# A change to a kernel

A Trainium2 kernel in raw Bass. Each change is traced through the code before it is run; then its result is given, and at the end why.

## The inputs

From the reference program:

~~~python
D_MODEL = 1024
BATCH = 1
SEQ = 128
DEPTH = 2
DEC_BATCH = 1
DEC_SEQ = 256
PAST_LEN = 128
GRID_W = 64
D_CONV = 512
CONV_K = 31
N_HEADS = 8
QK_NOPE = 64
QK_ROPE = 32
QK_DIM = QK_NOPE + QK_ROPE
V_DIM = 64
Q_LORA = 256
KV_LORA = 128
N_GROUPS = 4
EXPERTS_PER_GROUP = 4
N_EXPERTS = N_GROUPS * EXPERTS_PER_GROUP
TOP_K_IN_GROUP = 2
D_EXPERT = 256
ROPE_BASE = 10000.0
Q_BLOCK = 128
EPS = 1e-6
IN_W = 2 * D_CONV + Q_LORA + KV_LORA + QK_ROPE + 2 * D_MODEL
kernel_name = 'hybrid_conv_mla_hmoe_diffusion_step'
~~~

The reference program's inputs, by name, type and shape:

~~~text
x_prompt: float32 [1, 128, 1024]
x_sample: float32 [1, 256, 1024]
cache_ckv: float32 [1, 2, 128, 128]
cache_krope: float32 [1, 2, 128, 32]
c: float32 [1, 1024]
c_ctx: float32 [1024]
w_ada: float32 [2, 1024, 6144]
b_ada: float32 [2, 6144]
norm1: float32 [2, 1024]
w_in: float32 [2, 1024, 3488]
q_lora_norm: float32 [2, 256]
w_uq: float32 [2, 256, 768]
kv_lora_norm: float32 [2, 128]
w_ukv: float32 [2, 128, 1024]
q_norm: float32 [2, 96]
k_norm: float32 [2, 96]
w_o: float32 [2, 512, 1024]
conv_dw: float32 [2, 31, 512]
conv_dw_b: float32 [2, 512]
conv_ln_g: float32 [2, 512]
conv_ln_b: float32 [2, 512]
w_pw2: float32 [2, 512, 1024]
w_out: float32 [2, 1024, 1024]
norm2: float32 [2, 1024]
w_group: float32 [2, 1024, 4]
b_group: float32 [2, 4]
w_expert: float32 [2, 1024, 16]
b_expert: float32 [2, 16]
w1: float32 [2, 16, 1024, 256]
w3: float32 [2, 16, 1024, 256]
w2: float32 [2, 16, 256, 1024]
~~~

## The kernel

This version passes the check below. Parts that the changes do not touch are left out, as marked.

~~~python
from contextlib import ExitStack
import numpy as np
import concourse.bass as bass
from concourse import mybir
F32 = mybir.dt.float32
I32 = mybir.dt.int32
F32R = mybir.dt.float32r
ALU = mybir.AluOpType
ACT = mybir.ActivationFunctionType
AX_X = mybir.AxisListType.X
P = 128
LAYERS = 2
D = 1024
KD = D // P
CTX, LAT, PAST = 128, 256, 128
TOK = CTX + LAT
TT = TOK // P
KEYS = TOK + PAST
KT = KEYS // P
GRID_W = 64
DC = 512
KC = DC // P
TAPS = 31
HALF = TAPS // 2
H, NOPE, ROPE, VD = 8, 64, 32, 64
QK = NOPE + ROPE
NF = ROPE // 4
QL, KVL = 256, 128
LAT_W = QL + KVL + ROPE
SMALL = 328
GROUPS, EPG = 4, 4
EXPERTS = GROUPS * EPG
FE = 256
EPS = 1e-6
U_CTX = HALF
U_LAT = HALF + CTX + HALF
U_W = U_LAT + LAT + HALF
Z_W = U_W - 2 * HALF
Z_LAT = CTX + HALF
UNIT = 2048
SLOTS = 6
ADA_UNITS = 6 * D * KD // UNIT
ADA_FIRST = 2 * D * KD // UNIT
ADA_COLS = UNIT // KD
ADA_HEAD = 4
NEXT_LAST = 2
def pre_stream():
    ada = iter(range(ADA_FIRST, ADA_UNITS))
    out = [("lat", 0), ("lat", 1)] + [("ada", next(ada)) for _ in range(ADA_HEAD)]
    for c in range(KC):
        out += [("glu", c), ("ada", next(ada))]
    out += [("uq", 0), ("ukv", 0)]
    for c in range(KD):
        out += [("gate", c), ("ada", next(ada))]
    nxt = iter(range(ADA_FIRST))
    for name in ("wo", "pw2"):
        for c in range(2):
            out += [(name, c), ("next", next(nxt))]
    for c in range(4):
        out.append(("wout", c))
        if c < 4 - NEXT_LAST:
            out.append(("next", next(nxt)))
    return out + [("next", n) for n in nxt]
PRE = pre_stream()
PRE_AT = {e: n for n, e in enumerate(PRE)}
PRE_UNITS = len(PRE)
GROUP_UNITS = 3 * EPG
SPLIT = [e for e in PRE if e[0] in ("lat", "glu", "gate", "wo", "pw2", "wout")]
SPLIT_AT = {e: n for n, e in enumerate(SPLIT)}
PRE_SPLITS = len(SPLIT)
EARLY_SPLITS = SPLIT_AT[("wo", 0)]
MOE_PLACES = 4
def place_of(n):
    if SPLIT_AT[("gate", 0)] <= n < EARLY_SPLITS:
        return (n - SPLIT_AT[("gate", 0)]) % 2
    return (n - EARLY_SPLITS) % 3 if n >= EARLY_SPLITS else n % 3
GROUP = [("up", 0, 0), ("up", 0, 1), ("up", 1, 0), ("up", 1, 1), ("down", 0, 0), ("up", 2, 0), ("up", 2, 1),
         ("down", 1, 0), ("up", 3, 0), ("up", 3, 1), ("down", 2, 0), ("down", 3, 0)]
GROUP_AT = {e: n for n, e in enumerate(GROUP)}
_FIELDS = [("b_ada", 48), ("norm1", KD), ("norm2", KD), ("dw", KC * TAPS), ("dw_b", KC), ("ln_g", KC),
# ... lines 81 to 83 left out
FIELD = {}
NPAR = 0
# ... lines 86 to 88 left out
NR = GROUPS + EXPERTS
C_ID, C_ONE, C_TRI, C_SLOT, C_SEL, C_ROPE, C_ORD, C_ADA = 0, 128, 256, 384, 512, 514, 514 + 64, 514 + 68
NCONST = C_ADA + 16
CONV_TMP = 2 * KD - 3
CONV_GLU = [0, 8, 8, 10]
CONV_GATES = [12, 6, 6, 6, 6, 6, 6, 9]
AHEAD = 3
EXPERT_STEPS = [("split", 3), ("split", 4), ("places", 0), ("gate", 0), ("split", 5), ("turn", 0), ("split", 6),
                ("gate", 1), ("split", 7), ("split", 8), ("turn", 1), ("split", 9), ("gate", 2), ("split", 10),
                ("turn", 2), ("split", 11), ("gate", 3), ("split", 12), ("turn", 3), ("split", 13), ("gather", 0),
                ("split", 14), ("sum", 0), ("sum", 1), ("gather", 1)]
BACK_BANKS = (6, 4, 0, 1, 7, 5, 6, 4)
def group_steps(last):
    return [(kind, n) for kind, n in EXPERT_STEPS
            if not (last and (kind == "gather" or kind == "split" and n >= GROUP_UNITS))]
def adas_after(kind, c):
    n = PRE_AT[(kind, c)] + 1
    out = []
    while n < PRE_UNITS and PRE[n][0] in ("ada", "next"):
        out.append(PRE[n])
        n += 1
    return out
LATT_AFTER = 2
def pre_jobs():
    jobs = []
    def add(name, index, taker, bank=None):
        if bank is None:
            bank = add.next
            add.next = (add.next + 1) % add.banks
        jobs.append((name, index, bank, taker))
    turning = []
    def add_ada(entry):
        if turning:
            add("adaT", turning.pop(), "dve")
        if entry is not None:
            add("ada", entry, "dve")
            turning.append(entry)
    add.next, add.banks = 0, 8
    add("ss", 0, "act")
    for e in adas_after("lat", 1):
        add_ada(e)
    for t in range(TT):
        add("lat", t, "dve")
    for c in range(KC):
        add("glu_a", c, "dve")
        add("glu_b", c, "act")
        for e in adas_after("glu", c):
            add_ada(e)
        if c == LATT_AFTER:
            for n in range(3):
                add("latT", n, "dve")
    for j in range(2 * TT):
        add("q", j, "act")
    for t in range(KT):
        add("k", t, "act")
        add("v", t, "act")
    for c in range(KD):
        add("gate", 2 * c, "act")
        add("gate", 2 * c + 1, "act")
        for e in adas_after("gate", c):
            add_ada(e)
    add_ada(None)
    add("mean", 0, "dve")
    for h in range(H):
        add("qT", h, "act")
    add("var", 0, "act")
    for h in range(H):
        add("kT", h, "act")
    add.next, add.banks = 0, 5
    for i in range(H * TT + 2):
        if i < H * TT:
            add("s", i, "act")
        if i >= 2:
            add("pT", i - 2, "dve" if i % 2 == 0 else "act")
    for t in range(TT):
        add("o", t, "dve", 5 + t)
    add.next, add.banks = 0, 8
    for c in range(4):
        add("oT", c, "dve")
    for name, units, per in (("wo", 2, 4), ("pw2", 2, 4), ("wout", 4, 2)):
        for n in range(units):
            for c in range(per):
                add(name, n * per + c, "dve")
            if (name, n) != ("wout", 3):
                for e in adas_after(name, n):
                    add_ada(e)
    add_ada(None)
    add("ss", 1, "act")
    for e in adas_after("wout", 3):
        add_ada(e)
    add_ada(None)
# ... lines 180 to 184 left out
JOBS = pre_jobs()
JOB = {(n, i): k for k, (n, i, _, _) in enumerate(JOBS)}
FULL_JOBS = [j for j in JOBS if j[0] != "o"]
FULL = {(n, i): k for k, (n, i, _, _) in enumerate(FULL_JOBS)}
TAKEN = {}
# ... lines 190 to 192 left out
JOB_ADA = {e: n for n, e in enumerate(i for name, i, _, _ in JOBS if name == "ada")}
ADA_ORDER = list(JOB_ADA)
N_TAKEN = {who: sum(j[3] == who for j in JOBS) for who in ("act", "dve")}
def build(nc, wfirst, wpre, wmoe, x0, cond, par_in, const_in, x_out, ckv_out, kr_out):
    ctx = ExitStack()
    with ctx:
        def sem(name):
            return ctx.enter_context(nc.semaphore(name))
        def up32(n):
            return (n + 31) // 32 * 32
        where = [up32(nc.sbuf_base)]
        names = set()
        def place(name, n, dt=F32, at=None):
            assert name not in names
            names.add(name)
            if at is None:
                at = region(n)
            return nc.alloc_sbuf_tensor_at(name, [P, n], dt, offset=at)[:, :]
        def region(n):
            at = where[0]
            where[0] = up32(at + 4 * n)
            return at
        def v3(a, c):
            return a.rearrange("p (c n) -> p c n", c=c)
# ... lines 217 to 231 left out
        rounds, before = counts[0:1, 0:LAYERS], counts[0:1, LAYERS:2 * LAYERS + 1]
        h_hi = v3(place("h_hi", KD * TOK, F32R), KD)
        h_lo = v3(place("h_lo", KD * TOK, F32R), KD)
# ... lines 235 to 290 left out
        def sm(n):
            at[0] += n
            return small[:, at[0] - n:at[0]]
# ... lines 294 to 324 left out
        ps = ctx.enter_context(nc.psum_tensor("ps", [P, 8, 512], F32))
# ... lines 326 to 332 left out
        def pf(name):
            a, b = FIELD[name]
            return par[:, a:b]
        route_w = pf("route_w").rearrange("p (c n) -> p c n", c=KD)
        dw = pf("dw").rearrange("p (c n) -> p c n", c=KC)
        def slot(s, n=1):
            return ring[:, s * UNIT:(s + n) * UNIT]
# ... lines 340 to 355 left out
        split_used = sem("split_used")
# ... lines 357 to 368 left out
        psum_full = sem("psum_full")
# ... lines 370 to 373 left out
        h_ready = sem("h_ready")
# ... lines 375 to 411 left out
        def pre_slot(n):
            return (ADA_FIRST + n) % SLOTS
        def landed16(eng, l, done):
            return eng.snap(l * (16 * (PRE_UNITS // SLOTS)) + done * (16 * (GROUP_UNITS // SLOTS)))
        def turns_in(n):
            return 16 * ((ADA_FIRST + n) // SLOTS + 1)
        def settle(eng):
            eng.sem_inc(settled, 1)
        def rounds_before(eng, l):
            settle(eng)
            return eng.value_load(before[0:1, bass.ts(l, 1)], min_val=0, max_val=3 * GROUPS * LAYERS)
        def passes(eng, l):
            settle(eng)
            return eng.value_load(rounds[0:1, bass.ts(l, 1)], min_val=1, max_val=3)
        def wait_full(eng, l, name, index=0):
            eng.wait_ge(psum_full, l * len(FULL_JOBS) + (FULL[(name, index)] + 1))
        def wait_taken(eng, l, name, index=0):
            who, n = TAKEN[(name, index)]
            eng.wait_ge(taken[who], l * N_TAKEN[who] + (n + 1))
        def ps_of(name, index=0):
            return ps[:, JOBS[JOB[(name, index)]][2], :]
        def splits_before(eng, l, done):
            return eng.snap(l * PRE_SPLITS + done * GROUP_UNITS)
        def wait_made(eng, base, n):
            eng.wait_ge(split_lo, base + (n + 2))
        def make_hi(eng, base, use16, n):
            at = PRE_AT[SPLIT[n]]
            eng.wait_ge(w_landed[pre_slot(at)], use16 + turns_in(at))
            earlier = [m for m in range(EARLY_SPLITS if n >= EARLY_SPLITS else 0, n) if place_of(m) == place_of(n)]
            if earlier:
                eng.wait_ge(split_used, base + (earlier[-1] + 1))
            nc.scalar.activation(w_hi[place_of(n)], slot(pre_slot(at)), ACT.Copy).then_inc(split_hi, 1)
        def make_lo(eng, base, n):
            eng.wait_ge(split_hi, base + (n + 1))
            nc.vector.tensor_tensor(w_lo[place_of(n)], slot(pre_slot(PRE_AT[SPLIT[n]])),
                                    w_hi[place_of(n)].bitcast(F32), ALU.subtract).then_inc(split_lo, 1)
        def lower(out, whole, leading):
            return nc.vector.tensor_tensor(out, whole, leading.bitcast(F32), ALU.subtract)
# ... lines 450 to 476 left out
                def experts(i, g, layers_first=False):
                    split_base = splits_before(sp, l, i)
                    if layers_first:
                        sp.wait_ge(raw_used, raw_base + (ADA_FIRST + n_raw))
                        settle(sp)
                    for m in range(GROUP_UNITS):
                        back = 0 if layers_first and m < SLOTS else m - SLOTS + 1
                        sp.wait_ge(split_lo, split_base + (PRE_SPLITS + back + 1))
                        sp.dma_start(slot(pre_slot(m)), wmoe[l, g, m]).then_inc(w_landed[pre_slot(m)], 16)
# ... lines 486 to 530 left out
        def _(pe):
            mm = nc.tensor.matmul
            held = []
            def first(ins):
                if held:
                    ins.then_inc(held.pop(0), 1)
                return ins
            def transposes(out, srcs):
                for n, src in enumerate(srcs):
                    m = nc.tensor.transpose(out[:, n * P:(n + 1) * P], src, ident)
                    if n == 0 and len(srcs) > 1:
                        first(m)
                return m
            def product(out, lhs, rhs):
                n = len(lhs)
                for i in range(n):
                    m = mm(out, lhs[i], rhs[i], start=(i == 0), stop=(i == n - 1))
                    if i == 0 and n > 1:
                        first(m)
                return m
            def split_product(out, lhs, rhs, start=True, stop=True, await_chunk=None):
                n = len(lhs)
                for i, ((lh, ll), (rh, rl)) in enumerate(zip(lhs, rhs)):
                    if await_chunk is not None:
                        await_chunk(i)
                    for j, (a, b) in enumerate(((lh, rh), (lh, rl), (ll, rh))):
                        m = mm(out, a, b, start=(start and i == 0 and j == 0), stop=(stop and i == n - 1 and j == 2))
                        if i == 0 and j == 0:
                            first(m)
                return m
            def ada_rows_of(w, out):
                w = v3(w, KD)
                for c in range(2):
                    for j in range(4):
                        m = mm(out[32 * j:32 * j + 32, 0:ADA_COLS], condp[:, 2 * j + c, :], w[:, 2 * j + c, :],
                               start=(c == 0), stop=(c == 1))
                        if c == 0 and j == 0:
                            first(m)
                return m
            def ada_columns(out, place):
                for c in range(2):
                    m = mm(out[:, 2 * c:2 * c + 2], ada_rows[:, place, c * P:(c + 1) * P], sel, start=True, stop=True)
                    if c == 0:
                        first(m)
                return m
            pe.wait_ge(loaded, 32)
            pe.wait_ge(condp_ready, 1)
            for n in range(ADA_FIRST + 1):
# ... lines 579 to 583 left out
                if n:
                    pe.wait_ge(ada_taken, n)
                    if n > 2:
                        pe.wait_ge(adaT_taken, n - 2)
                    held.append(raw_used)
                    ada_columns(ps[:, 2 + n % 2, :], (n - 1) % 2).then_inc(adaT_full, 1)
            assert not held
            with pe.Fori(0, LAYERS) as l:
                done = rounds_before(pe, l)
# ... lines 593 to 595 left out
                stage = []
                def begin(name, index=0, source=None):
                    j = JOB[(name, index)]
                    bank = JOBS[j][2]
                    earlier = [(n, i) for n, i, b, _ in JOBS[:j] if b == bank][-1:] + ([source] if source else [])
                    last = {TAKEN[e][0]: e for e in sorted(earlier, key=lambda e: TAKEN[e][1])}
                    for e in last.values():
                        wait_taken(pe, l, *e)
                    return ps[:, bank, :]
                def raw_unit(kind, c):
                    at = PRE_AT[(kind, c)]
                    pe.wait_ge(w_landed[pre_slot(at)], base16 + turns_in(at))
                    return slot(pre_slot(at))
                def split_unit(kind, c, chunks, width=None):
                    n = SPLIT_AT[(kind, c)]
                    wait_made(pe, base, n)
                    used = chunks * width if width else UNIT
                    hi, lo = (v3(a[place_of(n)][:, 0:used], chunks) for a in (w_hi, w_lo))
                    return lambda a, b: [(hi[:, d, a:b], lo[:, d, a:b]) for d in range(chunks)]
                def pairs(hi, lo, chunks, a, b):
                    return [(hi[:, d, a:b], lo[:, d, a:b]) for d in range(chunks)]
                def ada(entry):
                    if stage:
                        last = stage.pop()
                        out = begin("adaT", last)
                        wait_taken(pe, l, "ada", last)
                        ada_columns(out, JOB_ADA[last] % 2).then_inc(psum_full, 1)
                    if entry is not None:
                        w = raw_unit(*entry)
                        out = begin("ada", entry)
                        ada_rows_of(w, out).then_inc(psum_full, 1)
                        held.append(raw_used)
                        stage.append(entry)
                def square_sum(which):
                    out = begin("ss", which)
                    pe.wait_ge(squares_added, l * 2 + (which + 1))
                    mm(out[:, 0:TOK], ones, rs[:, 0:TOK], start=True, stop=True).then_inc(psum_full, 1)
                square_sum(0)
                for e in adas_after("lat", 1):
                    ada(e)
                lat = split_unit("lat", 0, 4, LAT_W)(0, LAT_W) + split_unit("lat", 1, 4, LAT_W)(0, LAT_W)
                for t in range(TT):
                    out = begin("lat", t)
                    rows = pairs(h_hi, h_lo, KD, t * P, (t + 1) * P)
                    split_product(out[:, 0:LAT_W], rows, lat,
                                  await_chunk=(lambda i: pe.wait_ge(h_ready, l * KD + (i + 1))) if t == 0 else None
                                  ).then_inc(psum_full, 1)
                held.extend([split_used, split_used])
                tokens = pairs(h_hi, h_lo, KD, 0, TOK)
                for c in range(KC):
                    w = split_unit("glu", c, KD)
                    for half, name in enumerate(("glu_a", "glu_b")):
                        out = begin(name, c)
                        split_product(out[:, 0:TOK], w(half * P, (half + 1) * P), tokens).then_inc(psum_full, 1)
                    held.append(split_used)
                    for e in adas_after("glu", c):
                        ada(e)
                    if c == LATT_AFTER:
                        for n in range(3):
                            out = begin("latT", n, source=("lat", TT - 1))
                            transposes(out, [cq[:, t, n * P:(n + 1) * P] if n < 2 else ckv[:, t, :] for t in range(TT)]
                                       ).then_inc(psum_full, 1)
                w = raw_unit("uq", 0)
                for j in range(2 * TT):
                    t, half = divmod(j, 2)
                    out = begin("q", j, source=("latT", 1))
                    n = H * QK // 2
                    product(out[:, 0:n], [cqT[:, c, t * P:(t + 1) * P] for c in range(2)],
                            [w[:, c * H * QK + half * n:c * H * QK + (half + 1) * n] for c in range(2)]
                            ).then_inc(psum_full, 1)
                held.append(raw_used)
                w = raw_unit("ukv", 0)
                for t in range(KT):
                    for half, name in enumerate(("k", "v")):
                        out = begin(name, t, source=("latT", 2))
                        product(out[:, 0:512], [ckvT[:, t * P:(t + 1) * P]], [w[:, half * 512:(half + 1) * 512]]
                                ).then_inc(psum_full, 1)
                held.append(raw_used)
                for c in range(KD):
                    w = split_unit("gate", c, KD)
                    for half in range(2):
                        out = begin("gate", 2 * c + half)
                        split_product(out[:, 0:TOK], w(half * P, (half + 1) * P), tokens).then_inc(psum_full, 1)
                    held.append(split_used)
                    for e in adas_after("gate", c):
                        ada(e)
                ada(None)
                out = begin("mean")
                pe.wait_ge(conv_done, l + 1)
                pe.wait_ge(conv_pool_done, l + 1)
                product(out[:, 0:Z_W], [ones] * KC, [z[:, c, :] for c in range(KC)]).then_inc(psum_full, 1)
                for n, (name, tiles) in enumerate((("qT", TT), ("kT", KT))):
                    pe.wait_ge(qk_ready, l * 2 + (n + 1))
                    for hd in range(H):
                        out = begin(name, hd)
                        transposes(out[0:QK, :], [q[:, t, hd, :] if n == 0 else k[:, t, hd, :] for t in range(tiles)]
                                   ).then_inc(psum_full, 1)
                    if n == 0:
                        out = begin("var")
                        pe.wait_ge(z_squared, l + 1)
                        product(out[:, 0:Z_W], [ones] * KC, [u[:, c, HALF:HALF + Z_W] for c in range(KC)]
                                ).then_inc(psum_full, 1)
                def scores(i):
                    hd, t = divmod(i, TT)
                    out = begin("s", i, source=("kT", H - 1))
                    keys = kT[0:QK, hd, 0:CTX] if t == 0 else kT[0:QK, hd, CTX:KEYS]
                    n = CTX if t == 0 else LAT + PAST
                    product(out[:, 0:n], [qT[0:QK, hd, t * P:(t + 1) * P]], [keys]).then_inc(psum_full, 1)
                def weigh(i):
                    hd, t = divmod(i, TT)
                    n = 1 if t == 0 else KT - 1
                    out = begin("pT", i)
                    wait_taken(pe, l, "s", i)
                    for b in range(n):
                        m = nc.tensor.transpose(out[:, b * P:(b + 1) * P], probs[:, i % 3, b * P:(b + 1) * P], ident)
                    m.then_inc(psum_full, 1)
                    return hd, t, n
                def attend(i, hd, t, n):
                    wait_taken(pe, l, "pT", i)
                    k0 = 0 if t == 0 else 1
                    o_ps = ps[:, 5 + t, hd * VD:(hd + 1) * VD]
                    for b in range(n):
                        m = mm(o_ps, probsT[:, i % 2, b * P:(b + 1) * P], v[:, k0 + b, hd * VD:(hd + 1) * VD],
                               start=(b == 0), stop=(b == n - 1))
                    m.then_inc(pv_done, 1)
# ... lines 721 to 732 left out
                for c in range(4):
                    out = begin("oT", c, source=("o", TT - 1))
                    transposes(out, [o[:, t, c * P:(c + 1) * P] for t in range(TT)]).then_inc(psum_full, 1)
                def widen(name, units, rhs, await_chunk):
                    per = KD // units
                    for n in range(units):
                        w = split_unit(name, n, len(rhs))
                        for c in range(per):
                            out = begin(name, n * per + c)
                            split_product(out[:, 0:TOK], w(c * P, (c + 1) * P), rhs,
                                          await_chunk=await_chunk if n + c == 0 else None).then_inc(psum_full, 1)
                        held.append(split_used)
                        if (name, n) != ("wout", 3):
                            for e in adas_after(name, n):
                                ada(e)
                widen("wo", 2, pairs(oT_hi, oT_lo, 4, 0, TOK), lambda i: wait_taken(pe, l, "oT", 3) if i == 0 else None)
                widen("pw2", 2, pairs(cT_hi, cT_lo, KC, 0, TOK), lambda i: pe.wait_ge(conv_act, l + 1) if i == 0 else None)
                widen("wout", 4, pairs(h_hi, h_lo, KD, 0, TOK), lambda i: pe.wait_ge(merged, l * KD + (i + 1)))
                ada(None)
                square_sum(1)
# ... lines 753 to 756 left out
                for c in range(KD):
                    pe.wait_ge(h_raw, l * KD + (c + 1))
                    for t in range(TT):
                        m = mm(out[:, t * NR:(t + 1) * NR], h[:, c, t * P:(t + 1) * P], route_w[:, c, :],
                               start=(c + t == 0), stop=(c == KD - 1 and t == TT - 1))
                m.then_inc(psum_full, 1)
                out = begin("rank")
                pe.wait_ge(onehot_ready, l + 1)
                n = TT * GROUPS
                mm(out[:, 0:n], tri, oh_g.rearrange("p t g -> p (t g)"), start=True, stop=False)
                mm(out[:, GROUPS:n], ones, oh_sum[:, 0:TT - 1, :].rearrange("p t g -> p (t g)"), start=False, stop=True)
                mm(out[:, n:n + GROUPS], ones, oh_sum[:, TT - 1, :], start=True, stop=True).then_inc(psum_full, 1)
                for j in range(2 * TT):
                    t, half = divmod(j, 2)
                    out = begin("hrow", j)
                    transposes(out, [h[:, half * 4 + b, t * P:(t + 1) * P] for b in range(4)]).then_inc(psum_full, 1)
                assert not held
                pe.wait_ge(routed, l + 1)
# ... lines 775 to 810 left out
                    def turn(e):
                        pe.wait_ge(hm_ready, i * EPG + (e + 1))
                        if e < 2:
                            pe.wait_ge(pickT_taken, i + 1)
                        else:
                            pe.wait_ge(hT_taken, i * EPG + (e - 1))
                        transposes(ps[:, 6 + e % 2, :], [hm[:, e % 2, b * P:(b + 1) * P] for b in range(2)]
                                   ).then_inc(hT_full, 1)
                    def down(e):
                        m = GROUP_AT[("down", e, 0)]
                        wait_made(pe, mbase, m)
                        pe.wait_ge(hT_taken, i * EPG + (e + 1))
                        hi, lo = v3(w_hi[m % MOE_PLACES], 2), v3(w_lo[m % MOE_PLACES], 2)
                        for half in range(2):
                            a, b = half * 512, (half + 1) * 512
                            m = split_product(
                                ps[:, half, :], [(hT_hi[:, e % 2, c, :], hT_lo[:, e % 2, c, :]) for c in range(2)],
                                [(hi[:, c, a:b], lo[:, c, a:b]) for c in range(2)], start=(e == 0), stop=(e == EPG - 1))
                        m.then_inc(w2_done, 1)
                        held.append(split_used)
# ... lines 831 to 867 left out
        def _(act):
            af = nc.scalar.activation
            count = [0]
            def chain(ins):
                count[0] += 1
                ins.then_inc(act_order, 1)
                act.wait_ge(act_order, count[0])
            def rewind():
                if count[0]:
                    act.sem_clear(act_order)
                    count[0] = 0
# ... lines 879 to 881 left out
            with act.Fori(0, LAYERS) as l:
# ... lines 883 to 886 left out
                def hi(n):
                    make_hi(act, base, base16, n)
                def norm(which):
                    for c in range(KD):
                        if which == 0:
                            act.wait_ge(x_moe, done * KD + (c + 1))
                        else:
                            wait_taken(act, l, "wout", c)
                        af(h[:, c, :], x[:, c, :], ACT.Square).then_inc(sq_ready, 1)
                    if which == 0:
                        hi(0)
                    wait_full(act, l, "ss", which)
                    af(rs[:, 0:TOK], ps_of("ss", which)[:, 0:TOK], ACT.Sqrt, bias=eps[:, 0:1],
                       scale=1.0 / D).then_inc(taken["act"], 1)
                    if which == 0:
                        hi(1)
                    act.wait_ge(gain2_ready if which else layer_set, l + 1)
                    for c in range(KD):
                        act.wait_ge(xn_ready, l * 2 * KD + (which * KD + c + 1))
                        out, done_sem = (h, h_raw) if which else (h_hi, h_hi_done)
                        for st, (a, b) in enumerate(((0, CTX), (CTX, TOK))):
                            m = af(out[:, c, a:b], h[:, c, a:b], ACT.Identity, bias=mod[:, 24 * which + c, st:st + 1],
                                   scale=amp[:, 1, c, st:st + 1] if which else 1.0)
                        m.then_inc(done_sem, 1)
                norm(0)
                hi(2)
                for t in range(TT):
                    wait_full(act, l, "lat", t)
                    src = ps_of("lat", t)
                    for n, (a, b) in enumerate(((0, QL), (QL, QL + KVL), (QL + KVL, QL + KVL + ROPE))):
# ... lines 917 to 973 left out
                def soft(i):
                    hd, t = divmod(i, TT)
                    n = CTX if t == 0 else LAT + PAST
                    if i >= 3:
                        wait_full(act, l, "pT", i - 3)
                    act.wait_ge(max_ready, l * H * TT + (i + 1))
                    af(probs[:, i % 3, 0:n], ps_of("s", i)[:, 0:n], ACT.Exp, bias=row_max[:, i:i + 1],
                       accum_out=row_sum[:, t * H + hd:t * H + hd + 1]).then_inc(taken["act"], 1)
                def copy_pT(i):
                    n = CTX if i % TT == 0 else LAT + PAST
                    wait_full(act, l, "pT", i)
                    act.wait_ge(pv_done, l * H * TT + (i - 1))
                    af(probsT[:, i % 2, 0:n], ps_of("pT", i)[:, 0:n], ACT.Copy).then_inc(taken["act"], 1)
# ... lines 987 to 1007 left out
                for c in range(KD):
                    act.wait_ge(sum_raw, l * KD + (c + 1))
                    af(h_hi[:, c, :], gates[:, c, :], ACT.Copy).then_inc(sum_hi_done, 1)
                    if c == KD // 2 - 1:
                        hi(EARLY_SPLITS + 5)
# ... lines 1013 to 1027 left out
                def gathered(i, half):
                    act.wait_ge(hg_full, i * 3 + (half + 1))
                    af(hg_hi[:, 4 * half:4 * half + 4, :], v3(ps[:, 4 + half, :], 4), ACT.Copy).then_inc(hg_hi_done, 1)
                def make_hi_of(i):
                    mbase = act.snap(splits_before(act, l, i) + PRE_SPLITS)
                    m16 = act.snap(landed16(act, l, i) + 16 * (PRE_UNITS // SLOTS))
                    def hi(m):
                        act.wait_ge(w_landed[pre_slot(m)], m16 + turns_in(m))
                        act.wait_ge(split_used, mbase + (m - MOE_PLACES + 1))
                        af(w_hi[m % MOE_PLACES], slot(pre_slot(m)), ACT.Copy).then_inc(split_hi, 1)
                    return hi
# ... lines 1039 to 1041 left out
                    def places(_):
                        act.wait_ge(pickT_full, i + 1)
                        af(pickT, ps[:, 6, 0:TOK], ACT.Copy).then_inc(pickT_taken, 1)
                    def silu(e):
                        act.wait_ge(hid_full, i * EPG + (e + 1))
                        if e >= 2:
                            act.wait_ge(hm_ready, i * EPG + (e - 1))
                        af(hs[:, e % 2, :], ps[:, 2 + e % 2, 0:FE], ACT.Silu).then_inc(silu_done, 1)
                    def hT(e):
                        act.wait_ge(hT_full, i * EPG + (e + 1))
                        if e >= 2:
                            act.wait_ge(w2_done, i * EPG + (e - 1))
                        af(hT_hi[:, e % 2, :, :], v3(ps[:, 6 + e % 2, 0:FE], 2), ACT.Copy).then_inc(hT_hi_done, 1)
                    def total(half):
                        act.wait_ge(w2_done, i * EPG + EPG)
                        af(y_hi[:, half * 512:(half + 1) * 512], ps[:, half, :], ACT.Copy).then_inc(y_hi_done, 1)
# ... lines 1058 to 1074 left out
        def _(dve):
# ... lines 1076 to 1080 left out
            def mark(ins):
                count[0] += 1
                ins.then_inc(dve_order, 1)
                return count[0]
            def chain(ins):
                mark(ins)
                dve.wait_ge(dve_order, count[0])
            def rewind():
                dve.wait_ge(dve_order, count[0])
                dve.sem_clear(dve_order)
                count[0] = 0
# ... lines 1092 to 1099 left out
            def add_bias(out, src, bias):
                return vt(out, v3(src, 2), bias.unsqueeze(2).broadcast_to([P, 2, 2]), ALU.add)
# ... lines 1102 to 1111 left out
            dve.sem_inc(split_lo, 1)
            dve.sem_inc(x_moe, KD)
            dve.wait_ge(adaT_taken, ADA_FIRST)
            with dve.Fori(0, LAYERS) as l:
                done = rounds_before(dve, l)
                base = splits_before(dve, l, done)
                dve.wait_ge(par_loaded, l * 16 + 16)
                chain(copy(mod[:, 0:16, :], mod_next[:, :, :]))
                def gain(which, name):
                    return stt(amp[:, which, :, :], mod[:, 24 * which + 8:24 * which + 16, :], 1.0,
                               pf(name).unsqueeze(2).broadcast_to([P, KD, 2]), ALU.add, ALU.mult)
                gain(0, "norm1").then_inc(layer_set, 1)
                def lo(n):
                    make_lo(dve, base, n)
                stage = []
                def ada(entry):
                    if stage:
                        kind, n = last = stage.pop()
                        wait_full(dve, l, "adaT", last)
                        c = 2 * n
                        out = mod[:, c:c + 2, :] if kind == "ada" else mod_next[:, c:c + 2, :]
                        b0 = c - 16 if kind == "ada" else 32 + c
                        add_bias(out, ps_of("adaT", last)[:, 0:4], pf("b_ada")[:, b0:b0 + 2]).then_inc(taken["dve"], 1)
                    if entry is not None:
                        wait_full(dve, l, "ada", entry)
                        order = JOB_ADA[entry]
                        if order >= 2:
                            wait_full(dve, l, "adaT", ADA_ORDER[order - 2])
                        copy(ada_rows[:, order % 2, :], ps_of("ada", entry)[:, 0:ADA_COLS]).then_inc(taken["dve"], 1)
                        stage.append(entry)
                def norm(which, units):
                    wait_taken(dve, l, "ss", which)
                    chain(nc.vector.reciprocal(rs[:, 0:TOK], rs[:, 0:TOK]))
                    for c in range(KD):
                        if which == 0:
                            for st, (a, b) in enumerate(((0, CTX), (CTX, TOK))):
                                m = stt(h[:, c, a:b], x[:, c, a:b], amp[:, 0, c, st:st + 1], rs[:, a:b],
                                        ALU.mult, ALU.mult)
                        else:
                            m = vt(h[:, c, :], x[:, c, :], rs[:, 0:TOK], ALU.mult)
                        m.then_inc(xn_ready, 1)
                        if c in units:
                            ada(units[c])
                def add_squares(which, c):
                    dve.wait_ge(sq_ready, l * 2 * KD + (which * KD + c + 1))
                    m = vt(rs[:, 0:TOK], h[:, 0, :] if c == 1 else rs[:, 0:TOK], h[:, c, :], ALU.add)
                    if c < KD - 1:
                        chain(m)
                    else:
                        m.then_inc(squares_added, 1)
                for c in range(1, KD):
                    add_squares(0, c)
                lo(0)
                dve.wait_ge(layer_set, l + 1)
                units = adas_after("lat", 1)
                norm(0, {1: units[0], 5: units[1]})
                lo(1)
                for c in range(KD):
                    dve.wait_ge(h_hi_done, l * KD + (c + 1))
                    for st, (a, b) in enumerate(((0, CTX), (CTX, TOK))):
                        m = stt(h_lo[:, c, a:b], h[:, c, a:b], mod[:, c, st:st + 1],
                                h_hi[:, c, a:b].bitcast(F32), ALU.add, ALU.subtract)
                    m.then_inc(h_ready, 1)
                    if c in (1, 5):
                        ada(units[2 + c // 4])
                lo(2)
                dve.wait_ge(lat_rms, l + 1)
                chain(nc.vector.reciprocal(lat_r, lat_r))
                for t in range(TT):
                    src = ps_of("lat", t)
                    vs(cq[:, t, :], src[:, 0:QL], lat_r[:, t:t + 1], None, ALU.mult)
                    vs(ckv[:, t, :], src[:, QL:QL + KVL], lat_r[:, 3 + t:4 + t], None, ALU.mult)
                    copy(kr[:, t, :], src[:, QL + KVL:QL + KVL + ROPE]).then_inc(taken["dve"], 1)
                mark(copy(kr[:, TT, :], pf("cache_kr")))
                lo(3)
                lo(4)
                taps_done = [TAPS] + [0] * (KC - 1)
                last_tap = [0] * KC
                def conv_taps(chunks, n):
                    for _ in range(n):
                        c = min(range(1, chunks), key=lambda c: taps_done[c])
                        tap = taps_done[c]
                        if tap == TAPS:
                            return
                        src = u[:, c, tap:tap + Z_W]
                        if tap == 0:
                            wait_taken(dve, l, "glu_a", c)
                            m = vs(z[:, c, :], src, dw[:, c, 0:1], pf("dw_b")[:, c:c + 1], ALU.mult, ALU.add)
                        else:
                            dve.wait_ge(dve_order, last_tap[c])
                            m = stt(z[:, c, :], src, dw[:, c, tap:tap + 1], z[:, c, :], ALU.mult, ALU.add)
                        taps_done[c] += 1
                        if sum(taps_done) == KC * TAPS:
                            m.then_inc(conv_done, 1)
                        else:
                            last_tap[c] = mark(m)
                dve.wait_ge(u_cleared, l + 1)
                for c in range(KC):
# ... lines 1210 to 1213 left out
                    vt(u[:, c, U_LAT:U_LAT + LAT], src[:, CTX:TOK], sig[:, c % 2, CTX:TOK], ALU.mult
                       ).then_inc(taken["dve"], 1)
                    for e in adas_after("glu", c):
                        ada(e)
                    if c == LATT_AFTER:
# ... lines 1219 to 1226 left out
                    if c < KC - 1:
                        lo(5 + c)
                def bc_head(a, n):
                    return a.unsqueeze(2).broadcast_to([P, a.shape[1], n])
                def bc_row(a, heads):
                    return a.unsqueeze(1).broadcast_to([P, heads, a.shape[1]])
                def rotate(rows, tile):
                    part = rows[:, :, NOPE:QK].rearrange("p h (a s f) -> p h a s f", a=2, s=2)
                    x1, x2 = part[:, :, :, 0, :], part[:, :, :, 1, :]
                    tmp = [scratch[:, 0, n * 128:(n + 1) * 128].rearrange("p (h a f) -> p h a f", h=H, a=2)
                           for n in range(4)]
                    cos, sin = (rope[:, tile, s, :, :].unsqueeze(1).broadcast_to([P, H, 2, NF]) for s in range(2))
                    vt(tmp[0], x1, cos, ALU.mult)
                    vt(tmp[1], x2, sin, ALU.mult)
                    vt(tmp[2], x2, cos, ALU.mult)
                    chain(vt(tmp[3], x1, sin, ALU.mult))
                    chain(vt(x1, tmp[0], tmp[1], ALU.subtract))
                    return vt(x2, tmp[2], tmp[3], ALU.add)
# ... lines 1245 to 1260 left out
                def divide_queries():
                    dve.wait_ge(head_rooted, l + 1)
                    chain(nc.vector.reciprocal(head_r, head_r))
                    for t in range(TT):
                        mark(vt(q[:, t, :, :], q[:, t, :, :], bc_head(head_r[:, t * 8:t * 8 + 8], QK), ALU.mult))
                def gain_queries():
                    dve.wait_ge(dve_order, count[0])
                    for t in range(TT):
                        mark(vt(q[:, t, :, :], q[:, t, :, :], bc_row(pf("q_norm"), H), ALU.mult))
                def rotate_rows(rows):
                    dve.wait_ge(dve_order, count[0])
                    chain(rotate(rows[:, 1, :, :], 0))
                    rotate(rows[:, 2, :, :], 1).then_inc(qk_ready, 1)
                def divide_keys():
                    dve.wait_ge(qk_ready, l * 2 + 1)
                    for t in range(KT):
                        r8 = head_r[:, 24 + t * 8:32 + t * 8]
                        mark(vt(k[:, t, :, 0:NOPE], k[:, t, :, 0:NOPE], bc_head(r8, NOPE), ALU.mult))
                        mark(vt(k[:, t, :, NOPE:QK], bc_row(kr[:, t, :], H), bc_head(r8, ROPE), ALU.mult))
                def gain_keys():
                    dve.wait_ge(dve_order, count[0])
                    for t in range(KT):
                        mark(vt(k[:, t, :, :], k[:, t, :, :], bc_row(pf("k_norm"), H), ALU.mult))
# ... lines 1284 to 1305 left out
                def peak(i):
                    n = CTX if i % TT == 0 else LAT + PAST
                    wait_full(dve, l, "s", i)
                    nc.vector.tensor_reduce(row_max[:, i:i + 1], ps_of("s", i)[:, 0:n], AX_X, ALU.max, negate=True
                                            ).then_inc(max_ready, 1)
                def copy_pT(i):
                    n = CTX if i % TT == 0 else LAT + PAST
                    wait_full(dve, l, "pT", i)
                    if i >= 2:
                        dve.wait_ge(pv_done, l * H * TT + (i - 1))
                    copy(probsT[:, i % 2, 0:n], ps_of("pT", i)[:, 0:n]).then_inc(taken["dve"], 1)
# ... lines 1317 to 1347 left out
                def finish_sum(c):
                    dve.wait_ge(sum_hi_done, l * KD + (c + 1))
                    lower(h_lo[:, c, :], gates[:, c, :], h_hi[:, c, :]).then_inc(merged, 1)
                for c in range(KD):
                    wait_full(dve, l, "pw2", c)
# ... lines 1353 to 1385 left out
                def b4(a):
                    return a.unsqueeze(2).broadcast_to([P, TT, 4])
                def one_hot(dst, src, m):
                    chain(vt(tie, src, b4(m), ALU.is_ge))
                    chain(stt(tie, tie, -8.0, order4.unsqueeze(1).broadcast_to([P, TT, 4]), ALU.mult, ALU.add))
                    chain(nc.vector.tensor_reduce(low, tie, AX_X, ALU.min))
                    return vt(dst, tie, b4(low), ALU.is_equal)
# ... lines 1393 to 1446 left out
                def make_pick(g):
                    for t in range(TT):
                        m = vs(pick[:, t, :], slot_no, pos[:, t:t + 1], oh_g[:, t, bass.ts(g, 1)],
                               ALU.is_equal, ALU.mult)
                    m.then_inc(pick_ready, 1)
                def gathered(i, half):
                    dve.wait_ge(hg_hi_done, i * 2 + (half + 1))
                    lower(hg_lo[:, 4 * half:4 * half + 4, :], v3(ps[:, 4 + half, :], 4),
                          hg_hi[:, 4 * half:4 * half + 4, :]).then_inc(hg_dve, 1)
                    if half == 1:
                        dve.wait_ge(hg_full, i * 3 + 3)
                        copy(cwg, ps[:, 7, FE:FE + EPG]).then_inc(hg_dve, 1)
                def make_lo_of(i):
                    mbase = dve.snap(splits_before(dve, l, i) + PRE_SPLITS)
                    def lo(m):
                        dve.wait_ge(split_hi, mbase + (m + 1))
                        lower(w_lo[m % MOE_PLACES], slot(pre_slot(m)), w_hi[m % MOE_PLACES]).then_inc(split_lo, 1)
                    return lo
# ... lines 1465 to 1467 left out
                    def gated(e):
                        dve.wait_ge(silu_done, i * EPG + (e + 1))
                        if e == 0:
                            dve.wait_ge(hg_dve, i * 3 + 3)
                        if e >= 2:
                            dve.wait_ge(hT_full, i * EPG + (e - 1))
                        stt(hm[:, e % 2, :], hs[:, e % 2, :], cwg[:, e:e + 1], ps[:, 2 + e % 2, FE:2 * FE],
                            ALU.mult, ALU.mult).then_inc(hm_ready, 1)
                    def hT(e):
                        dve.wait_ge(hT_hi_done, i * EPG + (e + 1))
                        lower(hT_lo[:, e % 2, :, :], v3(ps[:, 6 + e % 2, 0:FE], 2), hT_hi[:, e % 2, :, :]
                              ).then_inc(hT_taken, 1)
                    def places(_):
                        if not last:
                            dve.wait_ge(pickT_full, i + 1)
                            make_pick(g_next)
                    def total(half):
                        dve.wait_ge(y_hi_done, i * 2 + (half + 1))
                        a, b = half * 512, (half + 1) * 512
                        lower(y_lo[:, a:b], ps[:, half, :], y_hi[:, a:b]).then_inc(y_dve, 1)
# ... lines 1488 to 1515 left out
def _fold(w, cols):
    kk, n = w.shape
    return w.reshape(kk // P, P, n // cols, cols).transpose(2, 1, 0, 3).reshape(n // cols, P, kk // P * cols)
def _unit(a):
    out = np.zeros((P, UNIT), np.float32)
    out[:, :a.shape[1]] = a
    return out[None]
def _pre_units(w, l):
    w_in = w["w_in"][l]
    i0, i3 = 2 * DC, 2 * DC + LAT_W
    glu = w_in[:, :i0].reshape(D, 2, KC, P).transpose(0, 2, 1, 3).reshape(D, i0)
    latent = _fold(w_in[:, i0:i3], LAT_W).reshape(P, 2, 4 * LAT_W)
    ukv = w["w_ukv"][l].reshape(KVL, H, NOPE + VD)
    ukv = np.concatenate([ukv[:, :, :NOPE].reshape(KVL, -1), ukv[:, :, NOPE:].reshape(KVL, -1)], axis=1)
    by = {"lat": np.concatenate([_unit(latent[:, n]) for n in range(2)]), "glu": _fold(glu, 256),
          "gate": _fold(w_in[:, i3:], 256), "uq": _unit(_fold(w["w_uq"][l], H * QK)[0]), "ukv": _unit(ukv),
          "pw2": _fold(w["w_pw2"][l], 512), "wo": _fold(w["w_o"][l], 512), "wout": _fold(w["w_out"][l], 256),
          "ada": _fold(w["w_ada"][l], ADA_COLS), "next": _fold(w["w_ada"][(l + 1) % LAYERS], ADA_COLS)}
    return np.stack([by[kind][n] for kind, n in PRE])
def _moe_units(w, l):
    w13 = np.concatenate([w["w1"][l], w["w3"][l]], axis=2)
    up = w13.reshape(EXPERTS, 2, 4, P, 2 * FE).transpose(0, 1, 3, 2, 4).reshape(EXPERTS, 2, P, UNIT)
    down = w["w2"][l].reshape(EXPERTS, 2, P, D).transpose(0, 2, 1, 3).reshape(EXPERTS, P, UNIT)
    return np.stack([np.stack([up[g * EPG + e, half] if kind == "up" else down[g * EPG + e] for kind, e, half in GROUP])
                     for g in range(GROUPS)])
def _columns(a):
    return a.reshape(-1, P).T
# ... lines 1543 to 1572 left out
def kernel(**inputs):
# ... lines 1574 to 1587 left out
    args = [nc.dram_tensor(n, a.shape, F32, kind="ExternalInput").ap() for n, a in arrays.items()]
    outs = [("x_out", (P, KD, TOK)), ("ckv_out", (LAYERS, P, CTX)), ("kr_out", (LAYERS, CTX, ROPE))]
    args += [nc.dram_tensor(n, s, F32, kind="ExternalOutput").ap() for n, s in outs]
# ... lines 1591 to 1595 left out
~~~

## The check

Each version is built for the chip and then run in the instruction-level simulator with its race detector on. The run must end, and the outputs must be finite and agree with the reference within bounds. A version can fail by a data race, a semaphore race, a deadlock, NaN or inf, wrong values, a read of memory that it has not written, or a refusal by the build. The simulator fills memory that was never written with NaN and refuses most reads of bytes that still belong to an earlier tile. The race detector takes semaphore waits and drains, with what follows from them, as order. Queue order serves between TensorE's matmuls and transposes, except in the row-tile case below; on another engine it does not order a compute instruction's write after an earlier compute instruction's read, whatever the distance. It also counts as data races, when nothing orders them, two engines on one PSUM bank and 32-partition quadrant, reads included; two matmuls from different row tiles of one tiling mode into one bank and quadrant; and two Pool instructions in which different Q7 cores both read or both write the same 16 partitions, the cores being counted from each operand's start partition. A wait on an engine's compute instruction covers its earlier compute instructions. Most reads of SBUF or PSUM bytes last written under another tensor's name are refused, padding included.

## Change 1, to the kernel above

~~~diff
--- before.py
+++ after.py
@@ -43,6 +43,7 @@
 ADA_FIRST = 2 * D * KD // UNIT
 ADA_COLS = UNIT // KD
 ADA_HEAD = 4
+LAT_ADA = (1, 3, 5)
 NEXT_LAST = 2
 def pre_stream():
     ada = iter(range(ADA_FIRST, ADA_UNITS))
@@ -631,16 +632,22 @@
                     pe.wait_ge(squares_added, l * 2 + (which + 1))
                     mm(out[:, 0:TOK], ones, rs[:, 0:TOK], start=True, stop=True).then_inc(psum_full, 1)
                 square_sum(0)
-                for e in adas_after("lat", 1):
-                    ada(e)
-                lat = split_unit("lat", 0, 4, LAT_W)(0, LAT_W) + split_unit("lat", 1, 4, LAT_W)(0, LAT_W)
-                for t in range(TT):
-                    out = begin("lat", t)
-                    rows = pairs(h_hi, h_lo, KD, t * P, (t + 1) * P)
-                    split_product(out[:, 0:LAT_W], rows, lat,
-                                  await_chunk=(lambda i: pe.wait_ge(h_ready, l * KD + (i + 1))) if t == 0 else None
-                                  ).then_inc(psum_full, 1)
-                held.extend([split_used, split_used])
+                units = adas_after("lat", 1)
+                ada(units[0])
+                outs = [begin("lat", t) for t in range(TT)]
+                for c in range(KD):
+                    if c % 4 == 0:
+                        w = split_unit("lat", c // 4, 4, LAT_W)(0, LAT_W)
+                    pe.wait_ge(h_ready, l * KD + (c + 1))
+                    for t in range(TT):
+                        m = split_product(outs[t][:, 0:LAT_W], pairs(h_hi, h_lo, KD, t * P, (t + 1) * P)[c:c + 1],
+                                          w[c % 4:c % 4 + 1], start=(c == 0), stop=(c == KD - 1))
+                        if c == KD - 1:
+                            m.then_inc(psum_full, 1)
+                    if c % 4 == 3:
+                        held.append(split_used)
+                    if c in LAT_ADA:
+                        ada(units[LAT_ADA.index(c) + 1])
                 tokens = pairs(h_hi, h_lo, KD, 0, TOK)
                 for c in range(KC):
                     w = split_unit("glu", c, KD)
@@ -1139,7 +1146,7 @@
                             wait_full(dve, l, "adaT", ADA_ORDER[order - 2])
                         copy(ada_rows[:, order % 2, :], ps_of("ada", entry)[:, 0:ADA_COLS]).then_inc(taken["dve"], 1)
                         stage.append(entry)
-                def norm(which, units):
+                def norm(which, units, below=None):
                     wait_taken(dve, l, "ss", which)
                     chain(nc.vector.reciprocal(rs[:, 0:TOK], rs[:, 0:TOK]))
                     for c in range(KD):
@@ -1150,6 +1157,10 @@
                         else:
                             m = vt(h[:, c, :], x[:, c, :], rs[:, 0:TOK], ALU.mult)
                         m.then_inc(xn_ready, 1)
+                        if below is not None and c:
+                            below(c - 1)
+                        if which == 0 and c == 2:
+                            lo(1)
                         if c in units:
                             ada(units[c])
                 def add_squares(which, c):
@@ -1164,16 +1175,14 @@
                 lo(0)
                 dve.wait_ge(layer_set, l + 1)
                 units = adas_after("lat", 1)
-                norm(0, {1: units[0], 5: units[1]})
-                lo(1)
-                for c in range(KD):
+                def below(c):
                     dve.wait_ge(h_hi_done, l * KD + (c + 1))
                     for st, (a, b) in enumerate(((0, CTX), (CTX, TOK))):
                         m = stt(h_lo[:, c, a:b], h[:, c, a:b], mod[:, c, st:st + 1],
                                 h_hi[:, c, a:b].bitcast(F32), ALU.add, ALU.subtract)
                     m.then_inc(h_ready, 1)
-                    if c in (1, 5):
-                        ada(units[2 + c // 4])
+                norm(0, {c: units[c // 2] for c in range(1, KD, 2)}, below)
+                below(KD - 1)
                 lo(2)
                 dve.wait_ge(lat_rms, l + 1)
                 chain(nc.vector.reciprocal(lat_r, lat_r))
~~~

### Trace

1. The diff, hunk by hunk.
 - `LAT_ADA = (1, 3, 5)`: a new constant used only by the PE body.
 - PE, latent stage: previously four `ada(e)` calls came first, then three `begin("lat", t)` each followed by its product. Now `ada(units[0])` comes first, then all three `begin("lat", t)` at once, then a chunk loop with `ada(units[1..3])` after chunks 1, 3 and 5. It touches banks of `lat`, `ada` and `adaT`, and the semaphores `psum_full`, `taken`, `h_ready`, `split_lo`, `split_used`, `raw_used`, `w_landed`.
 - DVE `norm`: gains `below`, calls `below(c - 1)` for c from 1, and `lo(1)` at c = 2 when `which == 0`.
 - DVE layer start: the separate loop over `h_lo` becomes `below`, with `norm(0, {1: units[0], 3: units[1], 5: units[2], 7: units[3]}, below)` and then `below(7)`.

2. Number of units. `ADA_FIRST = 2*1024*8/2048 = 8` and `ADA_UNITS = 24`. `pre_stream` puts lat 0, lat 1, then `ADA_HEAD` = 4 ada entries (8, 9, 10, 11), then glu 0. So `adas_after("lat", 1)` returns four entries, called e0 to e3. `units[LAT_ADA.index(c) + 1]` reaches indices 1, 2 and 3, which is in range. The DVE dictionary reaches `units[7 // 2] = units[3]`, also in range.

3. Does `psum_full` still rise in the order of `JOBS`? `pre_jobs` is unchanged: ss 0, ada e0, adaT e0, ada e1, adaT e1, ada e2, adaT e2, ada e3, lat 0, lat 1, lat 2. The new PE code increments for ss 0, then e0, then after chunk 1 for adaT e0 and e1, after chunk 3 for adaT e1 and e2, after chunk 5 for adaT e2 and e3, and after chunk 7 for lat 0 to 2. The sequence agrees, so each `wait_full` number still names the intended job.

4. Banks of these jobs. `add.next, add.banks = 0, 8` precedes `add("ss", 0, "act")`. Each `add` takes the next bank:
 - ss 0: 0
 - ada e0: 1
 - adaT e0: 2
 - ada e1: 3
 - adaT e1: 4
 - ada e2: 5
 - adaT e2: 6
 - ada e3: 7
 - lat 0: 0, lat 1: 1, lat 2: 2.
 The omitted lines of `pre_jobs` follow the last `add_ada(None)`, after `("ss", 1)`, while these calls are all printed before them.

5. What do the three early `begin` calls wait for? `begin` takes `[(n, i) for n, i, b, _ in JOBS[:j] if b == bank][-1:]`, the latest earlier job in the same bank, and calls `wait_taken` on it.
 - lat 0, bank 0: ss 0, taken by ACT through the `Sqrt` with `.then_inc(taken["act"], 1)`. PE has already issued ss 0, so this can be met.
 - lat 1, bank 1: ada e0, taken by DVE through `copy(ada_rows...)`. PE has issued it in `ada(units[0])`, so this can be met.
 - lat 2, bank 2: adaT e0, taken by DVE through `add_bias(...)`. Has PE issued adaT e0 by then?

6. Trace of PE `ada`. In `ada(units[0])`, `stage` is empty, so the `if stage:` block is skipped. Only e0's rows are issued, and `stage.append(entry)` leaves e0 pending. Its transpose, `ada_columns(out, ...).then_inc(psum_full, 1)`, is issued at the next `ada` call. That call is `ada(units[1])`, inside `if c in LAT_ADA` at c = 1, after `outs = [begin("lat", t) for t in range(TT)]` with TT = 3. So PE stops at the lat 2 wait before it can issue adaT e0.

7. Can DVE supply the take without that matmul? At l = 0 the DVE order is `lo(0)`, then `norm(0, ...)`:
 - c = 0: `xn_ready` rises to 1.
 - c = 1: `below(0)`, then `ada(e0)`. It waits for `psum_full >= 2`, which ss 0 and e0 give, copies, and `taken["dve"]` becomes 1.
 - c = 2: `below(1)`, `lo(1)`.
 - c = 3: `below(2)`, then `ada(e1)`. This first does `wait_full(dve, l, "adaT", last)`. adaT e0 has index 2 in `FULL_JOBS`, since no "o" job precedes it, so the wait is `psum_full >= 3`.
 PE has given 2. The third comes only from adaT e0.

8. Value of the lat 2 wait. The lines that fill `TAKEN` are left out. `wait_taken` uses `l * N_TAKEN[who] + (n + 1)`, with `N_TAKEN` counting the jobs per taker. In that job order adaT e0 is the second DVE job, so PE waits for 2. Might another printed DVE increment reach 2 earlier? The next increment of `taken["dve"]` after e0's copy is adaT e0's `add_bias`, behind the blocked wait. The latent and glu takes come later on the same queue. The cycle is PE waiting for DVE's take of adaT e0, and DVE waiting for PE's adaT e0.

9. Could ACT break it? ACT's `norm(0)` takes ss 0, does `hi(1)`, and adds the `mod` bias as `xn_ready` rises. It increments `sq_ready`, `taken["act"]`, `split_hi` and `h_hi_done`, none of which is `psum_full` or `taken["dve"]`. It then waits for more `xn_ready`, since DVE halts after c = 3 with that count at 4. So nothing outside the cycle advances it.

10. Does anything race before the halt? `below(c)` reads `h[:, c]` and `h_hi[:, c]` after `dve.wait_ge(h_hi_done, l * KD + (c + 1))`. ACT wrote that `h_hi` chunk after `xn_ready`, so the wait covers DVE's earlier write of `h[:, c]` as well. `h_lo` is first written here, and PE does not read it before its `h_ready` wait. The `mod` columns that `below` reads are 0 to 7; they come from the chained copy of `mod_next`. adaT entries write columns from c = 16 up (n = 8). No overlap.

11. Does the early `lo(1)` create a second cycle? It needs `split_hi` at base + 2, from ACT's `hi(1)`, issued right after ss 0's `Sqrt` and ahead of the ACT loop that writes `h_hi`. `hi(1)` waits for the lat 1 weight to land. It has no earlier place among n < 1 to wait for: `place_of(1) = 1` and `place_of(0) = 0`. This move closes without a dependency on the blocked PE.

12. The remaining chunk loop. Interleaving three accumulations in banks 0, 1 and 2 would use one bank per group, so one group's `start=True` clears no other's bits, per the Trainium skill's page on PSUM: the cleared zero region is the output's bank in the quadrants written. `held` also gets its `split_used` after chunk 3 and chunk 7. These instructions are never reached.

13. Weighing. The operands and shapes raise no build refusal in the printed lines, and the early DVE accesses are ordered. The certain fault is the circular wait at `begin("lat", 2)` in the first layer: PE needs adaT e0 taken, while its issue lies behind that very wait. It holds on every schedule, so the forecast is a deadlock.

Verdict before the run: it deadlocks (chance of passing: 2 in 100).

### Result

The version deadlocked.

~~~text
DeadlockException: Deadlock detected!
simulate(): machine quiescent with 8 timeline(s) still parked — deadlock:
  Core 0: PE waits for DVE, DVE waits for PE.
  The program has branches, so an instruction said to be still to come may never run.
  Core 0: PE is stuck at I-7369 (FusedRegOps, just before kernel.py:558): psum_taken_by_dve (Sem136) is 1 and must be >= 2. DVE I-5609 (TensorCopy, kernel.py:1147) adds 1 on each pass of its loop, and DVE is stuck in that loop at I-5631; 109 more instructions would add to it.
  Core 0: DVE is stuck at I-5631 (TensorTensor, kernel.py:1108): psum_full (Sem134) is 2 and must be >= 3. PE I-1177 (Matmult, kernel.py:633) adds 1 on each pass of its loop, and PE is stuck in that loop at I-7369; 195 more instructions would add to it.
  Core 0: ACT is stuck at I-4380 (Activation, kernel.py:915): xn_ready (Sem139) is 4 and must be >= 5. DVE I-5594 (TensorScalarPtr, kernel.py:1155) adds 1 on each pass of its loop, and DVE is stuck in that loop at I-5631; 15 more instructions would add to it.
  Core 0: SP is stuck at I-7288 (FusedRegOps, just before kernel.py:477): raw_used (Sem110) is 8 and must be >= 9. PE I-1222 (Matmult, kernel.py:558) would add 1, but comes 2 instructions after I-7369, where PE is stuck; 25 more instructions would add to it.
  Core 0: PL is stuck at I-893 (EventSemaphore, just before kernel.py:513): psum_taken_by_dve (Sem136) is 1 and must be >= 11. DVE I-
~~~

## Trying a fix

Steps 6 to 8 found it: PE's wait for psum_taken_by_dve >= 2 is `begin("lat", 2)`; DVE's for psum_full >= 3 is adaT e0. That transpose shares bank 2 and comes later. The latent sums need three banks that no interleaved ada job uses, or they would also be overwritten.

~~~diff
--- before.py
+++ after.py
@@ -125,10 +125,11 @@
             add("ada", entry, "dve")
             turning.append(entry)
-    add.next, add.banks = 0, 8
+    add.next, add.banks = 0, 5
     add("ss", 0, "act")
     for e in adas_after("lat", 1):
         add_ada(e)
     for t in range(TT):
-        add("lat", t, "dve")
+        add("lat", t, "dve", 5 + t)
+    add.next, add.banks = 3, 8
     for c in range(KC):
         add("glu_a", c, "dve")
~~~

The latent sums hold banks 5 to 7, so `begin("lat", t)` has nothing pending to await. The ada jobs cycle through 0 to 4; each reuse awaits a take already reachable: ss 0, e0, adaT e0. Job order stays, and `glu_a` 0 starts at bank 3 as before. The remaining risk is a hidden race at the layer boundary or from the early `h_lo` writes, where some lines are left out. Chance of passing: 88 in 100.

The patched version passed the check.

The run confirms that the deadlock is gone and no second fault shows, though not on a chip, where it was not run. The patch cures the fault and keeps the interleaving. Eight early jobs, ss 0 and seven ada and adaT jobs, now share five banks, so ada e2, adaT e2 and ada e3 await the takes of ss 0, ada e0 and adaT e0, which the `h_ready` waits before them already imply. `add.next, add.banks = 3, 8` was not tested alone.

## Why change 1 failed

A wait that claims a PSUM bank can be met only if the bank's previous job has already been issued on the same queue. The rule comes from `begin`, which waits for the take of the latest earlier job there. Before the change, PE made all four `ada` calls ahead of the first `begin("lat", t)`, which issued adaT e0 in time.

The code's waits decide this. A chip executing them would hang as well (not run); the Trainium skill's hang page lists unsatisfiable semaphore waits as a cause.

The trace in hindsight. Steps 5 to 7 decided it.

Step 12 is false in "would use one bank per group": by step 4's own list bank 2 serves two groups, lat 2 and adaT e0. If PE had got past the wait, adaT e0's `start=True` after chunk 1 would have landed in lat 2's open accumulation. The patched version puts lat 2 in bank 7, which none of the interleaved `ada` and `adaT` jobs uses, so it lacks that clash.

Step 8 rested on the left-out filling of `TAKEN`; the message settles its value of 2.

To carry over. When a loop is changed to hold several PSUM banks open while other jobs are interleaved, list the previous job of each bank and check that its producer is issued before the wait that claims the bank. Check also that no interleaved job uses a bank held open.
